# A change to a kernel

A Trainium2 kernel in raw Bass. Each change is traced through the code before it is run; then its result is given, and at the end why.

## The inputs

From the reference program:

~~~python
D_MODEL = 1024
BATCH = 1
SEQ = 512
DEPTH = 2
HEAD_DIM = 64
N_HEADS_A = 8
N_HEADS_B = 8
N_KV_HEADS_B = 2
DILATED_BRANCHES = ((128, 1), (512, 4), (2048, 16))
WINDOW_B = 128
REL_BUCKETS = 32
REL_MAX_DIST = 1024
N_REL_HEADS = N_HEADS_A + N_HEADS_B
D_ATTN_IN = (3 * N_HEADS_A + N_HEADS_B + 2 * N_KV_HEADS_B) * HEAD_DIM
D_ATTN_OUT = (N_HEADS_A + N_HEADS_B) * HEAD_DIM
RWKV_HEAD = 64
RWKV_HEADS = D_MODEL // RWKV_HEAD
DECAY_LORA = 64
AAA_LORA = 64
GATE_LORA = 128
D_FF = 4 * D_MODEL
N_ATTN_LAYERS = (DEPTH + 1) // 2
N_RWKV_LAYERS = DEPTH // 2
NORM_EPS = 1e-6
GN_EPS = 64e-5
NEG_INF = -1e30
F32 = jnp.float32
DEPTH_2 = 1
PLE_DIM = 256
S5_WIDTH = 512
S5_GROUP = 16
S5_GROUPS = S5_WIDTH // S5_GROUP
S5_STATE = 64
S5_DT_MIN = 1e-3
S5_DT_MAX = 1e-1
LRU_WIDTH = 1280
LRU_HEADS = 10
LRU_HEAD_DIM = LRU_WIDTH // LRU_HEADS
LRU_C = 8.0
CONV_WIDTH = 4
IN_COLS = 2 * S5_WIDTH + 2 * LRU_WIDTH + 2 * D_MODEL
_drawn_inputs = setup_inputs
def setup_inputs(seed=0):
    out = dict(first_inputs(seed))
    for name, value in second_inputs(seed + 1).items():
        if name != "x":
            out[name + "_2"] = value
    return out
def setup_inputs(seed=0):
    import zlib
    import numpy as np
    out = dict(_drawn_inputs(seed))
    spreads = {}
    factors = {'attn_sink': 8.0,
     'rk_gn_b': 4.613,
     'rk_w1': 5.709,
     'rk_w2': 6.013,
     's5_a_re_2': 64.0,
     's5_a_im_2': 37.576,
     's5_log_dt_2': 45.056,
     's5_b_re_2': 52.864,
     's5_b_im_2': 54.632,
     's5_c_re_2': 52.768,
     's5_c_im_2': 51.952,
     'conv_b_2': 5.697,
     'lru_b_a_2': 44.761,
     'lru_b_x_2': 8.0,
     'g_post_2': 2.849}
    for name, (base, spread) in spreads.items():
        noise = np.random.default_rng([zlib.crc32(name.encode()), seed]).standard_normal(out[name].shape)
        drawn = base * np.exp(spread * noise) if base else spread * noise
        out[name] = __import__('jax').numpy.asarray(drawn.astype(out[name].dtype))
    for name, factor in factors.items():
        out[name] = (out[name] * factor).astype(out[name].dtype)
    return out
~~~

## The kernel

This version passes the check below. Parts that the changes do not touch are left out, as marked.

~~~python
from contextlib import ExitStack
import numpy as np
import concourse.bass as bass
from concourse import mybir
P = 128
SEQ = 512
D = 1024
DT = D // P
FF = 4 * D
FT = FF // P
HEAD = 64
NORM_EPS = 1e-6
GN_EPS = 64e-5
NEG = -1e30
ARENA = 30800
# ... lines 16 to 24 left out
XT = S5W // P
LRUW = 1280
LT = LRUW // P
CONV = 4
# ... lines 29 to 36 left out
SINK_AT = 4
PAD = SEQ + 2
LPAD = SEQ + CONV - 1
F32 = mybir.dt.float32
F32R = mybir.dt.float32r
ALU = mybir.AluOpType
ACT = mybir.ActivationFunctionType
AX = mybir.AxisListType
DENSE = [
    ("qk", 13, DT), ("v", 5, DT), ("attn_out", DT, DT),
    ("up0a", FT // 2, DT), ("down0a", DT, FT // 2), ("up0b", FT // 2, DT), ("down0b", DT, FT // 2),
    ("r", DT, DT), ("lora_w", 1, DT), ("k", DT, DT), ("lora_a", 1, DT), ("lora_g", 2, DT), ("rv", DT, DT), ("o", DT, DT),
# ... lines 49 to 55 stand in the diff
    for name, n, k in DENSE:
        first_block[name], first_tile[name] = len(last_tile), tile
        units = n * k
        for b in range(-(-units // UPB)):
            last = min(units, (b + 1) * UPB) - 1
            last_tile.append(tile + last // k + 1)
            split += name in SPLIT
            split_count.append(split)
        tile += n
    return first_block, first_tile, last_tile, split_count
FIRST_BLOCK, FIRST_TILE, LAST_TILE, SPLIT_COUNT = plan()
SHAPE = {name: (n, k) for name, n, k in DENSE}
NBLOCKS = len(LAST_TILE)
IN_TILES = ([("s5x", x) for x in range(XT)] + [("lrux", x) for x in range(LT)] + [("gs", x) for x in range(DT)]
            + [("gl", x) for x in range(DT)] + [("s5g", x) for x in range(XT)] + [("lrug", x) for x in range(LT)])
IN_COLUMN = {"s5x": 0, "s5g": XT, "lrux": 2 * XT, "lrug": 2 * XT + LT, "gs": 2 * XT + 2 * LT, "gl": 2 * XT + 2 * LT + DT}
# ... lines 72 to 77 left out
GATED = 2 * DT + XT + LT
# ... lines 79 to 85 left out
for _name, _n in [("norm_g", 8 * DT), ("mu_prev", 6 * DT), ("mu_next", 6 * DT), ("k_k", DT), ("k_a", DT),
                  ("r_k", DT), ("gn_w", DT), ("gn_b", DT), ("w0", 2 * DT), ("a0", 2 * DT), ("g_pre", DT),
                  ("g_post", DT), ("a_re", ST), ("a_im", ST), ("log_dt", ST), ("s5_d", XT),
                  ("conv_w", CONV * LT), ("conv_b", LT), ("b_a", LT), ("b_x", LT), ("lam", LT),
# ... lines 90 to 141 left out
def program(nc, t, out):
    ctx = ExitStack()
    with ctx:
# ... lines 145 to 147 left out
        def sem(name):
            if name not in sems:
                sems[name] = ctx.enter_context(nc.semaphore(name))
            return sems[name]
        def rounded(name, buf, width, first=0, dtype=F32R):
            return nc.alloc_sbuf_tensor_at(name, [P, width], dtype, offset=nc.lookup_mloc(buf).addr + 4 * first)
        ring = sb("ring", RING * BLOCK)
        ring_lo = rounded("ring_lo", ring, RING * BLOCK)
# ... lines 156 to 158 left out
        u_lo = rounded("u_lo", u, DT * PAD)
# ... lines 160 to 164 left out
        der = sb("der", 6 * DT + DT + 8 * ST + 2 * LT)
        s5c = sb("s5c", ST * 2 * 32)
        arena = sb("arena", ARENA)
# ... lines 168 to 170 left out
        top = [0]
        def take(width):
            a = arena[:, top[0]:top[0] + width]
            top[0] += width
            assert top[0] <= ARENA, top[0]
            return a
        def take_rounded(name, width):
            take(width)
            return rounded(name, arena, width, top[0] - width)
        def take_parts(name, width):
            value, low = take(width), rounded(name + "_lo", arena, width, top[0] - width)
            return value, low, take_rounded(name + "_hi", width)
        def bank(b, width=SEQ):
            return ps[:, b * SEQ:b * SEQ + width]
        def tile(buf, i):
            return buf[:, bass.ts(i, SEQ)]
# ... lines 187 to 206 left out
        SP4, SP8 = 56 + 8 * ST, 56 + 8 * ST + LT
        def derived(at, n=1):
            return der[:, at:at + n]
        wbuf = take(DT * SEQ)
        stage0 = top[0]
        qT = take(DT * SEQ)
        kT = take(5 * SEQ)
        vtok = take(4 * 640)
        attnT = take(DT * SEQ)
        bias = [take(SINK_W) for _ in range(4)]
        s_sb = [take(SINK_AT + SEQ) for _ in range(4)]
        p_sb = [take(SINK_AT + SEQ) for _ in range(4)]
# ... lines 219 to 223 left out
        attnT_lo = rounded("attnT_lo", arena, DT * SEQ, bias0 - DT * SEQ)
        attnT_hi = rounded("attnT_hi", arena, DT * SEQ, top[0] - DT * SEQ)
        s5_in = arena[:, bias0:bias0 + ST * 64]
        s5_t = [arena[:, bias0 + ST * (64 + 32 * n):bias0 + ST * (96 + 32 * n)] for n in range(2)]
        tmp0 = bias0 + ST * 128
        top[0] = stage0
        mid, mid_lo, mid_hi = take_parts("mid", FT // 2 * SEQ)
        mlp_u_hi = take_rounded("mlp_u_hi", DT * SEQ)
        relu = [take(SEQ) for _ in range(2)]
        turn_a, turn_b = [take(SEQ) for _ in range(2)], [take(SEQ) for _ in range(2)]
        turn_cs = [take(2 * SEQ) for _ in range(2)]
        top[0] = stage0
        rT = wbuf
        kk = take(DT * SEQ)
        kTr = take(DT * SEQ)
        vTr = take(DT * SEQ)
        lo_w, lo_a = take(SEQ), take(SEQ)
        lo_g = [take(SEQ) for _ in range(2)]
        lora2 = take(6 * P)
        pair0 = top[0]
        mixb = [take(DT * SEQ) for _ in range(2)]
        top[0] = pair0
        ring_hi_values = rounded("ring_hi_values", ring_hi, RING * BLOCK, dtype=F32)
        of_u, of_ring, of_ring_hi = [[b[:, n * SEQ:(n + 1) * SEQ] for n in range(RING * BLOCK // SEQ)]
                                     for b in (u, ring, ring_hi_values)]
        over_mixes = [take(SEQ) for _ in range(2 * DT)]
        beside = [take(SEQ) for _ in range((ARENA - top[0]) // SEQ - 1)] + [rstd[:, :]]
# ... lines 251 to 260 left out
        o_sb, dev = beside[2:4], beside[4:6]
        st_p = [take(CH) for _ in range(2)]
        p_end = [[take(NCH) for _ in range(2)] for _ in range(2)]
        def over_pairs(body):
            def of_pair(i):
                return (lambda per, c=0: i * per + c) if 0 <= i < DT else None
            for i in range(DT):
                body(i % 2, of_pair(i), of_pair(i - 1), of_pair(i + 1))
        def pair_tile(buf, n):
            return buf[:, bass.ds(n(SEQ), SEQ)]
        def pair_col(name, n, d=0):
            return cols[:, bass.ds(n(1, COLS[name] + d * DT), 1)]
# ... lines 273 to 282 stand in the diff
        def s5_pair(j, part):
            at = s5_at + (j % 4 * 4 + 2 * part) * SEQ
            return arena[:, at:at + 2 * SEQ]
        table_at = s5_at + 16 * SEQ
        s5_table = [arena[:, table_at + n * 2 * SEQ:table_at + (n + 1) * 2 * SEQ] for n in range(2)]
        s5b = sq
        sgt = free0[0:2]
        conv = [lrux[:, x * LPAD + CONV - 1:(x + 1) * LPAD] for x in range(LT)]
        conv_sum = free0[6:8]
        lru_a = [u[:, n * SEQ:(n + 1) * SEQ] for n in range(DT)] + free0[6:8]
        rate = [tile(wbuf, n) for n in range(DT)] + [sq[:, n * SEQ:(n + 1) * SEQ] for n in range(2)]
        i_t, fb = free0[2:4], free0[4:6]
        pT = s5g[:, 0:2 * SEQ]
# ... lines 296 to 310 left out
        def tmp(n):
            return arena[:, tmp0 + n * ST:tmp0 + (n + 1) * ST]
        y_ready, y_taken = sem("y_ready"), sem("y_taken")
# ... lines 314 to 316 left out
        def _(sp):
# ... lines 318 to 353 left out
            stream(RING, FIRST_BLOCK["attn_out"] - 1)
# ... lines 355 to 363 left out
            stream(FIRST_BLOCK["attn_out"] - 1, FIRST_BLOCK["attn_out"] + RING)
# ... lines 365 to 368 left out
            stream(FIRST_BLOCK["attn_out"] + RING, FIRST_BLOCK["r"] + RING)
# ... lines 370 to 372 left out
            sp.wait_ge(y_ready, FIRST_TILE["r"])
            load_lora2(0)
            stream(FIRST_BLOCK["r"] + RING, FIRST_BLOCK["o"])
# ... lines 376 to 379 left out
            b0, t0 = FIRST_BLOCK["w_in"], FIRST_TILE["w_in"]
            stream(FIRST_BLOCK["o"], b0 + RING)
# ... lines 382 to 391 left out
            for n in range(RING, len(IN_TILES)):
# ... lines 393 to 395 left out
                sp.wait_ge(y_ready, LAST_TILE[b0 + n - RING])
                slot = (b0 + n) % RING
                sp.dma_start(ring[:, slot * BLOCK:(slot + 1) * BLOCK], t["wall"][b0 + n]).then_inc(landed[slot], 16)
            assert loads == ST
            stream(FIRST_BLOCK["lru"], NBLOCKS)
        @block.tensor
        def _(pe):
            def dense(name, rhs, steps=1, rhs_ready=None, after=None, lead=None, midway=None):
                n, k = SHAPE[name]
                per = n // steps
                b0, t0 = FIRST_BLOCK[name], FIRST_TILE[name]
                def product(i, j, x):
                    unit = j * k + x
                    b = b0 + unit // UPB
                    if unit % UPB == 0 or x == 0:
                        if name in SPLIT:
# ... lines 412 to 419 left out
                    if name in SPLIT:
# ... lines 421 to 426 left out
                def bank_free(i, j):
                    if t0 + j >= 2:
                        pe.wait_ge(y_taken, i * per + (t0 + j - 1))
                def step(i):
                    first = 0
                    if lead is not None:
                        first = LEAD
                        for x in range(k):
                            lead(x)
# ... lines 436 to 441 left out
                    for j in range(first, per):
                        bank_free(i, j)
                        for x in range(k):
                            if midway is not None and x == k // 2:
                                midway(j)
# ... lines 447 to 462 left out
            def tile_before(n):
                return lambda j: mean_square(n, j - 1) if j else None
# ... lines 465 to 479 left out
            dense("qk", lambda x: (tile(attn_u_hi, x), u_lo_tile(x)), lead=split_tile(0))
# ... lines 481 to 515 left out
            pe.wait_ge(y_taken, FIRST_TILE["qk"] + DT + 1)
            scores(0)
            t0, b0 = FIRST_TILE["v"], FIRST_BLOCK["qk"]
            for j in range(5):
                pe.wait_ge(y_taken, t0 + j - 1)
                first = SHAPE["qk"][0] * DT + j * DT
                b = b0 + first // UPB
# ... lines 523 to 534 left out
            pe.wait_ge(y_taken, FIRST_TILE["attn_out"])
# ... lines 536 to 545 left out
            dense("attn_out", lambda x: (tile(attnT_hi, x), tile(attnT_lo, x)),
                  rhs_ready=lambda j, x: pe.wait_ge(sem("attn_split"), 2 * (x % 4) + x // 4 + 1) if j == 0 else None,
                  midway=tile_before(1))
            mean_square(1, DT - 1)
            def mlp(n, first_norm):
                def up(part, **kw):
                    dense(f"up{n}{part}", lambda x: (tile(mlp_u_hi, x), u_lo_tile(x)), **kw)
                def down(half, **kw):
                    dense(f"down{n}{'ab'[half]}", lambda x: (tile(mid_hi, x), tile(mid_lo, x)), rhs_ready=lambda j, x: (
                        pe.wait_ge(sem("mid_split"), FT * n + FT // 2 * half + x + 1) if j == 0 else None), **kw)
                up("a", lead=split_tile(n + 1, first_norm))
                down(0, steps=4)
                up("b", steps=2)
                down(1, midway=tile_before(first_norm + 1))
# ... lines 560 to 590 left out
            for m, (name, _) in enumerate(MIXES):
# ... lines 592 to 598 left out
                if name in ("r", "k", "lora_g"):
                    dense(name, lambda x: tile(mixb[m % 2], x), lead=mix_ready)
                else:
                    dense(name, lambda x: tile(mixb[m % 2], x), rhs_ready=mix_once)
            pe.wait_ge(y_taken, FIRST_TILE["o"])
# ... lines 604 to 646 left out
            def pair(parity, n, prev, nxt):
                F = feats[parity]
# ... lines 649 to 651 left out
                    each_crossed(A[d], F[d]["be"], F[d]["al"]).then_inc(sem("scores_ready"), 1)
# ... lines 653 to 682 left out
                        each_half(B[d], R[d]["TT"], R[d]["X"], l, 1 - d).then_inc(sem("dt_ready"), 1)
# ... lines 684 to 776 left out
            dense("o", lambda x: tile(rT, x), lead=last_outputs, midway=tiles_before)
# ... lines 778 to 781 left out
            def s5_in(p):
# ... lines 783 to 786 left out
                pe.wait_ge(y_taken, FIRST_TILE["w_in"] + p // 2 + 1)
# ... lines 788 to 813 left out
            dense("w_in", lambda x: (tile(in_u_hi, x), u_lo_tile(x)), lead=split_tile(3), after=s5_slot)
            t0, b0 = FIRST_TILE["lru"], FIRST_BLOCK["lru"]
            for n in range(2 * LT):
                pe.wait_ge(y_taken, t0 + n - 1)
                if n % UPB == 0:
                    b = b0 + n // UPB
                    pe.wait_ge(landed[b % RING], 16 * (b // RING + 1))
                at = ((b0 + n // UPB) % RING) * BLOCK + n % UPB * P
                pe.wait_ge(sem("conv_ready"), n // 2 + 1)
                nc.tensor.matmul(bank((t0 + n) % 2), ring[:, at:at + P], conv[n // 2], start=True, stop=True
                                 ).then_inc(y_ready, 1)
            dense("glu", lambda x: tile(s5x, x),
                  rhs_ready=lambda j, x: pe.wait_ge(sem("gelu_ready"), x + 1) if j == 0 else None)
            dense("w_bs", lambda x: tile(s5g, x),
# ... lines 828 to 840 stand in the diff
                if n % 2 == 0 and x >= 2:
                    act.wait_ge(sem("sq_used"), DT * n + x - 1)
                nc.scalar.activation(square_tile(n, x), src, ACT.Square).then_inc(sem("sq_ready"), 1)
            def split_high(b, i=0, step=0):
                slot = slice(b % RING * BLOCK, (b % RING + 1) * BLOCK)
                act.wait_ge(landed[b % RING], i * (16 * step // RING) + 16 * (b // RING + 1))
                nc.scalar.activation(ring_hi[:, slot], ring[:, slot], ACT.Copy).then_inc(sem("weights_high"), 1)
            def split_u_high(n, u_hi):
                for x in range(DT):
                    act.wait_ge(sem("normed"), normed_before(n) + x + 1)
                    nc.scalar.activation(tile(u_hi, x), u_tile(x), ACT.Copy).then_inc(sem("u_high"), 1)
# ... lines 852 to 858 left out
            def pre_norm(n):
                for x in range(DT):
                    if n == 0:
                        act.wait_ge(sem("x_loaded"), 16)
                    else:
                        act.wait_ge(sem("h_ready"), (n // 2 - 1) * DT + x + 1)
                    if n in FOLDED:
                        g = col("norm_g", n * DT + x)
                        nc.scalar.activation(tile(mlp_u_hi, x), tile(h, x), ACT.Copy, scale=g).then_inc(sem("u_high"), 1)
# ... lines 868 to 870 left out
            def take_out(name, n, dst=wbuf, splits=0, splits_next=False):
                for x in range(DT):
                    if splits_next and x >= DT - AHEAD:
                        split_high(FIRST_BLOCK[name] + x + AHEAD)
                    if splits and x + AHEAD < DT + splits:
                        split_high(FIRST_BLOCK[name] + x + AHEAD)
                    act.wait_ge(y_ready, FIRST_TILE[name] + x + 1)
                    squares(n, x, bank((FIRST_TILE[name] + x) % 2))
                    nc.scalar.activation(tile(dst, x), bank((FIRST_TILE[name] + x) % 2), ACT.Copy).then_inc(y_taken, 1)
                    if x == DT - 2:
                        load_root()
                root_mean(n)
            def take_tile(name, x, dst, func=ACT.Copy, **kw):
                act.wait_ge(y_ready, FIRST_TILE[name] + x + 1)
                nc.scalar.activation(dst, bank((FIRST_TILE[name] + x) % 2), func, **kw).then_inc(y_taken, 1)
# ... lines 886 to 891 left out
            for x in range(3, DT):
                squares(0, x, tile(h, x))
                if x < 3 + AHEAD + 1:
                    split_high(x - 3)
# ... lines 896 to 902 left out
            nc.scalar.activation(tmp(10)[:, 0:LT], tmp(9)[:, 0:LT], ACT.Exp, scale=-1.0).then_inc(sem("lam_exp"), 1)
            nc.scalar.activation(tmp(1), derived(TH_, ST), ACT.Sin).then_inc(sem("s5_exp"), 1)
            nc.scalar.activation(tmp(2), derived(TH_, ST), ACT.Sin, scale=0.5).then_inc(sem("s5_exp"), 1)
            for x in range(DT):
                if x:
                    split_high(x + AHEAD)
# ... lines 909 to 911 left out
                act.wait_ge(y_ready, FIRST_TILE["qk"] + x + 1)
                nc.scalar.activation(by_block(tile(qT, x))[:, :, ::-1], by_block(bank((FIRST_TILE["qk"] + x) % 2)), ACT.Copy,
                                     scale=float(HEAD) ** -0.5).then_inc(y_taken, 1)
            for x in range(5):
                split_high(DT + x + AHEAD)
                take_tile("qk", DT + x, tile(kT, x))
            for x in range(5):
                split_high(DT + 5 + x + AHEAD)
# ... lines 920 to 934 left out
            def turned(n):
# ... lines 936 to 938 left out
                nc.scalar.activation(pt_sb[n % 4][:, 0:key_width(n)], bank(4 + n % 2, key_width(n)), ACT.Copy
                                     ).then_inc(sem("pt_taken"), 1)
            def output_high(idx):
                act.wait_ge(sem("o_ready"), 4 * (idx + 1))
                nc.scalar.activation(by_block(tile(attnT_hi, idx // 2 + idx % 2 * 4)), head_output(idx), ACT.Copy
# ... lines 944 to 953 left out
            take_out("attn_out", 1, splits=AHEAD)
            def turn_table(j):
# ... lines 956 to 965 left out
                nc.scalar.activation(c, c, ACT.Copy, scale=-2.0, bias=1.0).then_inc(sem("table_step"), 1)
                act.wait_ge(sem("table_step"), 4 * j + 4)
                act.dma_start(tables_dram[j], cs).then_inc(sem(f"table_stored_{j % 2}"), 16)
            def mlp(n, first_norm):
                split_high(FIRST_BLOCK[f"up{n}a"] + AHEAD)
                pre_norm(first_norm)
                def positive(j, i=0):
                    t0 = FIRST_TILE[f"up{n}{'ab'[j // (FT // 2)]}"] + j % (FT // 2)
                    act.wait_ge(y_ready, i * 8 + (t0 + 1))
                    act.wait_ge(y_taken, i * 8 + (t0 - 1))
                    nc.scalar.activation(relu[j % 2], bank(t0 % 2), ACT.Relu).then_inc(sem("relu_ready"), 1)
                def mid_high(j, i=0):
                    act.wait_ge(sem("mid_ready"), i * 8 + (n * FT + j + 1))
                    at = bass.ds(i * (8 * SEQ) + j % (FT // 2) * SEQ, SEQ)
                    nc.scalar.activation(mid_hi[:, at], mid[:, at], ACT.Copy).then_inc(sem("mid_high"), 1)
                for half, part in enumerate("ab"):
                    b0 = FIRST_BLOCK[f"up{n}{part}"]
                    if half == 0:
                        for j in range(LEAD):
                            positive(j)
                        for j in range(FT // 2):
                            if j:
                                split_high(b0 + j + AHEAD)
# ... lines 989 to 991 left out
                    else:
                        with act.Fori(0, 2) as i:
                            for j in range(8):
                                split_high(b0 + j + AHEAD, i, 8)
                                positive(FT // 2 + j, i)
                                mid_high(FT // 2 + j, i)
                    t0, b0 = FIRST_TILE[f"down{n}{part}"], FIRST_BLOCK[f"down{n}{part}"]
                    for x in range(DT):
                        for b in range(b0 + 2 * x + AHEAD, b0 + 2 * x + 2 + AHEAD):
                            if half == 0 or n == 1 or b < b0 + 2 * DT:
                                split_high(b)
                        if half == 0:
                            act.wait_ge(y_ready, t0 + x + 1)
                            nc.scalar.activation(tile(wbuf, x), bank((t0 + x) % 2), ACT.Copy).then_inc(y_taken, 1)
# ... lines 1006 to 1008 left out
                        else:
                            act.wait_ge(y_taken, t0 + x + 1)
# ... lines 1011 to 1017 left out
            def mix_starts(m):
                name, c = MIXES[m]
                if m >= 2:
                    before = MIXES[m - 2][0]
                    act.wait_ge(y_ready, FIRST_TILE[before] + SHAPE[before][0])
                for x in range(DT):
# ... lines 1024 to 1026 left out
                    nc.scalar.activation(tile(mixb[m % 2], x), u_tile(x), ACT.Copy, scale=der[:, at:at + 1]
# ... lines 1028 to 1036 left out
            def feature(n, F, step, d, b=3):
                act.wait_ge(sem("z_ready"), n(6, 2 * step + d + 1))
                z = bank(4 * d + b)
                if step == 0:
                    nc.scalar.activation(F[d]["al"], z, ACT.Sigmoid, bias=pair_col("w0", n, d)
                                         ).then_inc(sem("z_taken"), 1)
                elif step == 1:
                    nc.scalar.activation(F[d]["be"], z, ACT.Sigmoid, bias=pair_col("a0", n, d)
                                         ).then_inc(sem("z_taken"), 1)
                else:
                    nc.scalar.activation(F[d]["g"], z, ACT.Copy).then_inc(sem("z_taken"), 1)
# ... lines 1048 to 1071 left out
            act.wait_ge(y_taken, FIRST_TILE["lora_g"])
            kk_square(0)
            kk_square(1)
            for x in range(2):
                take_tile("lora_g", x, lo_g[x], ACT.Sigmoid)
# ... lines 1077 to 1103 left out
            def taken(dst, src, name):
                nc.scalar.activation(dst, src, ACT.Copy).then_inc(sem(name), 1)
# ... lines 1106 to 1114 left out
            def pair(parity, n, prev, nxt):
                F, G = feats[parity], feats[1 - parity]
# ... lines 1117 to 1119 left out
                for l in range(1, LEVELS):
# ... lines 1121 to 1123 left out
                    if nxt and l <= 2:
                        features(nxt, G, l - 1, 0)
# ... lines 1126 to 1134 left out
                    if l == 5:
                        act.wait_ge(sem("scores_ready"), n(11, 11))
                        for e in range(2):
                            ins = nc.scalar.activation(of_head(v_u[e], e), of_head(bank(3), e), ACT.Copy)
                        ins.then_inc(sem("v_turned"), 1)
                    if nxt and l in (3, 4):
                        decays(nxt, G, l - 3)
                for j in range(NCH):
# ... lines 1143 to 1145 left out
                    for d in range(2):
                        c = j if d == 0 else NCH - 1 - j
                        act.wait_ge(sem("u_ready"), n(16, 2 * j + d + 1))
                        nc.scalar.activation(v_u[1][0:HEAD, c * CH:(c + 1) * CH], bank(4 * d, 2 * CH)[0:HEAD, CH:2 * CH], ACT.Copy
                                             ).then_inc(sem("u_taken_too"), 1)
                    if nxt and j in (5, 6):
                        if prev:
                            act.wait_ge(sem("dir_gated"), prev(2, 2))
                        feature(nxt, G, 2, j - 5, 1)
# ... lines 1155 to 1165 left out
            take_out("o", 5, kTr, splits_next=True)
            mlp(1, 6)
            split_high(FIRST_BLOCK["w_in"] + AHEAD)
            pre_norm(8)
            split_u_high(8, in_u_hi)
            t0 = FIRST_TILE["w_in"]
            for n, (name, x) in enumerate(IN_TILES):
                if 0 < n < len(IN_TILES) - AHEAD:
                    split_high(FIRST_BLOCK["w_in"] + n + AHEAD)
                act.wait_ge(y_ready, t0 + n + 1)
                src = bank((t0 + n) % 2)
                if name == "s5x":
                    nc.scalar.activation(tile(s5x, x), src, ACT.Copy).then_inc(y_taken, 1)
                elif name == "lrux":
                    nc.scalar.activation(lrux[:, x * LPAD + CONV - 1:(x + 1) * LPAD], src, ACT.Copy).then_inc(y_taken, 1)
                elif name in ("gs", "gl"):
                    nc.scalar.activation(tile(gs if name == "gs" else gl, x), src, ACT.Sigmoid).then_inc(y_taken, 1)
                else:
                    k = n - XT - LT - 2 * DT
                    if k == 0:
                        act.wait_ge(sem("s5_out"), S5_PAIRS)
                    if k >= 2:
                        act.wait_ge(y_taken, t0 + n - 1)
                    nc.scalar.activation(sgt[k % 2], src, ACT.Sigmoid).then_inc(sem("silu_sigmoid"), 1)
# ... lines 1190 to 1193 left out
            t0 = FIRST_TILE["lru"]
            act.wait_ge(y_taken, t0)
            act.wait_ge(sem("gelu_ready"), XT)
            for x in range(LT):
                act.wait_ge(y_ready, t0 + 2 * x + 1)
                nc.scalar.activation(rate[x], bank((t0 + 2 * x) % 2), ACT.Sigmoid, bias=col("b_a", x)).then_inc(y_taken, 1)
                act.wait_ge(y_ready, t0 + 2 * x + 2)
                if x >= 2:
                    act.wait_ge(sem("lru_in"), x - 1)
                nc.scalar.activation(i_t[x % 2], bank((t0 + 2 * x + 1) % 2), ACT.Sigmoid, bias=col("b_x", x)).then_inc(y_taken, 1)
            def decay_rates(first, end):
                for x in range(first, end):
                    act.wait_ge(y_taken, t0 + 2 * x + 1)
                    nc.scalar.activation(lru_a[x], rate[x], ACT.Exp, scale=der[:, SP8 + x:SP8 + x + 1]).then_inc(sem("a_ready"), 1)
                    act.wait_ge(sem("a_ready"), x + 1)
                    nc.scalar.activation(rate[x], rate[x], ACT.Tanh, scale=der[:, SP4 + x:SP4 + x + 1]).then_inc(sem("tanh_ready"), 1)
            def glu_gate(x):
                at = FIRST_TILE["glu"] + 2 * x
# ... lines 1212 to 1218 stand in the diff
            glu_gate(1)
            decay_rates(7, LT)
            glu_gate(2)
            glu_gate(3)
            for x in range(LT):
                act.wait_ge(sem("tanh_ready"), x + 1)
# ... lines 1225 to 1234 stand in the diff
                nc.scalar.activation(sgt[x % 2], bank((FIRST_TILE["gate"] + x) % 2), ACT.Sigmoid).then_inc(y_taken, 1)
            for x in range(DT):
                act.wait_ge(sem("final"), x + 1)
                act.dma_start(out[:, x * SEQ:(x + 1) * SEQ], tile(gl, x)).then_inc(sem("out_stored"), 16)
            act.wait_ge(sem("out_stored"), 16 * DT)
        @block.vector
        def _(dve):
            V_ = nc.vector
            steps = [0]
            def mark(ins):
                steps[0] += 1
# ... lines 1246 to 1256 left out
            def pre_norm(n, g, split=None, u_hi=None):
                inverse_root(n)
                for x in range(DT + 2):
                    if x < DT:
                        scaled(g, x, tile(h, x), u_tile(x))
                    if split is not None and x >= 2:
                        dve.wait_ge(sem("u_high"), split * DT + x - 1)
                        V_.tensor_tensor(u_lo_tile(x - 2), u_tile(x - 2), tile(u_hi, x - 2).bitcast(F32), ALU.subtract
                                         ).then_inc(sem("u_split"), 1)
            def post_norm(n, g, buf=wbuf, split=None):
                inverse_root(n)
                for x in range(DT + 2):
                    if x < DT:
                        scaled(g, x, tile(buf, x), tile(buf, x))
                    if 1 <= x <= DT:
                        dve.wait_ge(sem("normed"), normed_before(n) + x)
                        V_.tensor_tensor(tile(h, x - 1), tile(h, x - 1), tile(buf, x - 1), ALU.add
                                         ).then_inc(sem("h_ready"), 1)
                    if split is not None and x >= 2:
                        dve.wait_ge(sem("u_high"), split * DT + x - 1)
                        V_.scalar_tensor_tensor(out=u_lo_tile(x - 2), in0=tile(h, x - 2),
                                                scalar=col("norm_g", (n + 1) * DT + x - 2),
                                                in1=tile(mlp_u_hi, x - 2).bitcast(F32), op0=ALU.mult, op1=ALU.subtract
                                                ).then_inc(sem("u_split"), 1)
# ... lines 1281 to 1298 left out
            link(TT(derived(PHL, ST), tmp(4), derived(PHH, ST), ALU.subtract))
            lam, y, z, z2, acc = cs("lam", LT), tmp(10)[:, 0:LT], tmp(11)[:, 0:LT], tmp(12)[:, 0:LT], tmp(13)[:, 0:LT]
            STT(out=tmp(9)[:, 0:LT], in0=lam, scalar=-1.0, in1=lam, op0=ALU.mult, op1=ALU.max).then_inc(sem("lam_abs"), 1)
# ... lines 1302 to 1329 left out
            link(TT(tmp(6), tmp(6), tmp(7), ALU.subtract))
# ... lines 1331 to 1339 left out
            link(TT(cout[:, :, 0, :], ca, cb, ALU.subtract))
# ... lines 1341 to 1356 left out
            link(TS(der[:, SP4:SP4 + LT], z2, 4.0, None, ALU.mult))
            link(TS(der[:, SP8:SP8 + LT], z2, -8.0, None, ALU.mult))
# ... lines 1359 to 1385 left out
            def output_low(idx):
                at = idx // 2 + idx % 2 * 4
                dve.wait_ge(sem("attn_high"), idx + 1)
                TT(by_block(tile(attnT_lo, at)), head_output(idx), by_block(tile(attnT_hi, at).bitcast(F32)), ALU.subtract
# ... lines 1390 to 1398 left out
            post_norm(1, ("norm_g", DT), split=1)
            def phase(j):
# ... lines 1401 to 1406 left out
                link(TT(a, a, b, ALU.subtract))
                link(STT(out=a, in0=iota, scalar=der[:, PHL + j:PHL + j + 1], in1=a, op0=ALU.mult, op1=ALU.add))
                link(TS(b, a, ROUND, -ROUND, ALU.add, ALU.add))
                TT(a, a, b, ALU.subtract).then_inc(sem("s5_phase"), 1)
            def mlp(n, first_norm, g):
                def evacuate(part, j, i=0):
                    t0, done = FIRST_TILE[f"up{n}{part}"], n * FT + "ab".index(part) * FT // 2
                    at = bass.ds(i * (8 * SEQ) + j * SEQ, SEQ)
                    dve.wait_ge(sem("relu_ready"), i * 8 + (done + j + 1))
                    TT(mid[:, at], bank((t0 + j) % 2), relu[j % 2], ALU.mult).then_inc(y_taken, 1)
                def middle(part, j, i=0):
                    t0, done = FIRST_TILE[f"up{n}{part}"], n * FT + "ab".index(part) * FT // 2
                    at = bass.ds(i * (8 * SEQ) + j * SEQ, SEQ)
                    dve.wait_ge(y_taken, i * 8 + (t0 + j + 1))
                    TT(mid[:, at], mid[:, at], bank(6), ALU.mult).then_inc(sem("mid_ready"), 1)
                    dve.wait_ge(sem("mid_high"), i * 8 + (done + j + 1))
                    TT(mid_lo[:, at], mid[:, at], mid_hi[:, at].bitcast(F32), ALU.subtract).then_inc(sem("mid_split"), 1)
# ... lines 1424 to 1442 left out
                t0 = FIRST_TILE[f"down{n}b"]
                for x in range(DT):
                    dve.wait_ge(y_ready, t0 + x + 1)
                    TT(tile(wbuf, x), tile(wbuf, x), bank((t0 + x) % 2), ALU.add).then_inc(y_taken, 1)
                post_norm(first_norm + 1, ("norm_g", (g + 1) * DT))
# ... lines 1448 to 1476 left out
            def features(n, F, ends_at, step):
                for d in range(2):
# ... lines 1479 to 1484 left out
                    elif step == 1:
                        dve.wait_ge(sem("decay_scanned"), n(2, d + 1))
                        TT(r["al"], r["ro"], r["al"], ALU.subtract).then_inc(sem("decay_summed"), 1)
# ... lines 1488 to 1519 left out
            def pair(parity, n, prev, nxt):
                F, G = feats[parity], feats[1 - parity]
# ... lines 1522 to 1530 left out
                    placed("TT", 1, "level", d * LEVELS).then_inc(sem("tt_started"), 1)
# ... lines 1532 to 1534 left out
                for l in range(1, LEVELS):
# ... lines 1536 to 1544 left out
                    if nxt and l in (1, 2):
                        features(nxt, G, p_end[1 - parity], l - 1)
# ... lines 1547 to 1558 left out
                    if l == 4:
                        if prev:
                            out_scaled(prev, G)
                            dve.wait_ge(sem("with_bonus"), prev(2, 2))
                            out_gated(prev, G)
                        if nxt:
                            features(nxt, G, p_end[1 - parity], 2)
                for j in range(NCH):
# ... lines 1567 to 1595 left out
                    if nxt and 3 <= j < 6:
                        features(nxt, G, p_end[1 - parity], j)
# ... lines 1598 to 1603 left out
            post_norm(5, ("norm_g", 5 * DT), kTr, split=2)
            mlp(1, 6, 6)
            pre_norm(8, ("g_pre", 0), 3, in_u_hi)
            t0 = FIRST_TILE["w_in"]
            def convolve(x):
                def tap(n):
                    return lrux[:, x * LPAD + n:x * LPAD + n + SEQ]
                part = conv_sum[x % 2]
                dve.wait_ge(y_taken, t0 + XT + x + 1)
                link(TS(part, tap(0), col("conv_w", x), col("conv_b", x), ALU.mult, ALU.add))
                for n in range(1, CONV):
                    ins = STT(out=part if n < CONV - 1 else conv[x], in0=tap(n), scalar=col("conv_w", n * LT + x),
# ... lines 1616 to 1626 left out
            def s5_state(j):
# ... lines 1628 to 1641 left out
                link(TT(va[:, hi], va[:, hi], vb[:, lo], ALU.subtract))
# ... lines 1643 to 1653 left out
                    skip((p - 3) // 2)
            skip(XT - 1)
            dve.wait_ge(sem("conv_zeroed"), 1)
            first = XT + LT + 2 * DT
            for k in range(XT + LT):
                dst = tile(s5g, k) if k < XT else tile(lrug, k - XT)
                dve.wait_ge(sem("silu_sigmoid"), k + 1)
                if k == 0:
                    dve.wait_ge(y_taken, t0 + first)
                TT(dst, bank((t0 + first + k) % 2), sgt[k % 2], ALU.mult).then_inc(y_taken, 1)
                if k < LT:
                    convolve(k)
# ... lines 1666 to 1673 stand in the diff
            for x in range(LT):
                a, b = lru_a[x], fb[x % 2]
                dve.wait_ge(sem("root_ready"), x + 1)
                link(STT(out=b, in0=a, scalar=1.0, in1=rate[x], op0=ALU.add, op1=ALU.mult))
                dve.wait_ge(sem("lru_in"), x + 1)
                TT(b, b, conv[x], ALU.mult).then_inc(sem("lru_b"), 1)
                dve.wait_ge(sem("lru_b"), x + 1)
                link(V_.tensor_tensor_scan(rate[x], a, b, 0.0, ALU.mult, ALU.add))
                TT(tile(lrug, x), tile(lrug, x), rate[x], ALU.mult).then_inc(sem("lru_gated"), 1)
# ... lines 1683 to 1693 stand in the diff
                TT(tile(gl, x), tile(gl, x), sgt[x % 2], ALU.mult).then_inc(sem("gated"), 1)
        @block.gpsimd
        def _(pool):
            G = nc.gpsimd
            up = u[:, :].rearrange("p (t n) -> p t n", t=DT)
            G.memset(up[:, :, 0:1], 0.0).then_inc(sem("pads_zeroed"), 1)
            G.memset(up[:, :, PAD - 1:PAD], 0.0).then_inc(sem("pads_zeroed"), 1)
            def split_low(b, i=0, step=0):
                slot = slice(b % RING * BLOCK, (b % RING + 1) * BLOCK)
                pool.wait_ge(sem("weights_high"), i * step + SPLIT_COUNT[b])
                G.tensor_tensor(ring_lo[:, slot], ring[:, slot], ring_hi[:, slot].bitcast(F32), ALU.subtract
                                ).then_inc(sem("weights_split"), 1)
            def split_stream(first, end):
                assert (end - first) % RING == 0
                with pool.Fori(0, (end - first) // RING) as i:
                    for j in range(RING):
                        split_low(first + j, i, RING)
            for b in range(FIRST_BLOCK["attn_out"] + AHEAD):
                split_low(b)
            pool.wait_ge(sem("s5c_ready"), 1)
            for i in range(4):
                if i:
                    pool.wait_ge(sem("p_ready"), 16 * i)
                for r in range(4):
                    head = i + 4 * (r % 2)
                    G.tensor_copy(s_sb[r][:, SINK_AT - 1:SINK_AT], small[:, 24 + head:25 + head]).then_inc(sem("sink_placed"), 1)
            for b in range(FIRST_BLOCK["attn_out"] + AHEAD, FIRST_BLOCK["up0a"]):
                split_low(b)
            split_stream(FIRST_BLOCK["up0a"], FIRST_BLOCK["r"])
            def stage_v(n):
                G.tensor_copy(v_st, pair_tile(vTr, n)).then_inc(sem("v_staged"), 1)
            def features(n, F, step):
                for d in range(2):
                    r = F[d]
                    if step == 0:
                        pool.wait_ge(sem("kd_factor"), n(2, d + 1))
                        G.tensor_tensor(r["kd"], r["kd"], pair_tile(kTr, n), ALU.mult).then_inc(sem("kd_ready"), 1)
                        G.tensor_tensor(r["be"], r["be"], pair_tile(kk, n), ALU.mult).then_inc(sem("rate_kk"), 1)
                    else:
                        pool.wait_ge(sem("decays_ready"), n(6, 3 * (d + 1)))
                        pool.wait_ge(sem("rate_kk"), n(2, d + 1))
                        G.tensor_tensor(r["be"], r["be"], r["ka"], ALU.mult).then_inc(sem("be_ready"), 1)
                        pool.wait_ge(sem("be_ready"), n(2, d + 1))
                        pool.wait_ge(sem("kd_ready"), n(2, d + 1))
                        G.tensor_tensor(r["ka"], r["ka"], r["kd"], ALU.mult).then_inc(sem("features_p"), 1)
            def units(name, d):
                eye = const("eye", 0, CH).unsqueeze(1).to_broadcast([P, NCH, CH])
                G.tensor_copy(chunks(R[d][name]), eye).then_inc(sem("t_filled" if name == "T" else "tt_filled"), 1)
            def pair(parity, n, prev, nxt):
                def level_mask(l, d):
                    G.tensor_tensor(chunks(R[d]["LM"]), chunks(R[d]["L"]), mask("level", d * LEVELS + l), ALU.mult
# ... lines 1745 to 1767 left out
            pool.wait_ge(y_taken, FIRST_TILE["o"])
            stage_v(first)
            for name in ("TT", "T"):
                for d in range(2):
                    units(name, d)
            over_pairs(pair)
            split_stream(FIRST_BLOCK["up1a"], FIRST_BLOCK["w_in"])
            pool.wait_ge(y_ready, FIRST_TILE["w_in"])
            G.memset(lrux.rearrange("p (t n) -> p t n", t=LT)[:, :, 0:CONV - 1], 0.0).then_inc(sem("conv_zeroed"), 1)
            split_stream(FIRST_BLOCK["w_in"], FIRST_BLOCK["lru"])
            for x in range(LT):
                pool.wait_ge(y_taken, FIRST_TILE["lru"] + 2 * x + 2)
                G.tensor_tensor(conv[x], conv[x], i_t[x % 2], ALU.mult).then_inc(sem("lru_in"), 1)
# ... lines 1781 to 1786 stand in the diff
def units(w):
    k, n = w.shape
    return w.reshape(k // P, P, n // P, P).transpose(2, 0, 1, 3)
def columns(a):
    return np.ascontiguousarray(a.reshape(-1, P).T)
def tiles(a):
    return np.ascontiguousarray(a.reshape(-1, P, a.shape[1]).transpose(1, 0, 2).reshape(P, -1))
def lay_out(**inputs):
    a = {n: np.asarray(v) for n, v in inputs.items()}
    zeros = np.zeros
    wi, wo = a["attn_w_in"][0], a["attn_w_out"][0]
    na = 8 * HEAD
    order = np.concatenate([np.arange(HEAD) + HEAD * hd for pair in range(4) for hd in (pair, pair + 4)])
    qk = np.concatenate([wi[:, 0:na], wi[:, 3 * na:4 * na][:, order], wi[:, na:2 * na], wi[:, 4 * na:4 * na + P]], axis=1)
# ... lines 1801 to 1803 left out
    glu = a["w_glu_2"][0]
    glu = np.concatenate([glu[:, o + x * P:o + (x + 1) * P] for x in range(XT) for o in (S5W, 0)], axis=1)
    lru = np.stack([w[0, n] for n in range(LT) for w in (a["lru_w_a_2"], a["lru_w_x_2"])])[:, None]
    w_in = units(a["w_in_2"][0])
    parts = {"qk": units(qk), "v": units(v), "attn_out": units(wo),
             "lora_w": units(both(a["rk_w1"])), "lora_a": units(both(a["rk_a1"])), "lora_g": units(both(a["rk_g1"])),
             "r": units(a["rk_w_r"][0]), "k": units(a["rk_w_k"][0]), "rv": units(a["rk_w_v"][0]), "o": units(a["rk_w_o"][0]),
             "w_in": np.stack([w_in[IN_COLUMN[name] + x] for name, x in IN_TILES]), "glu": units(glu), "w_bs": units(a["w_bs_2"][0]), "lru": lru,
             "w_bl": units(a["w_bl_2"][0]), "w_out": units(a["w_out_2"][0]), "ple": units(a["w_ple_2"][0]),
             "gate": units(a["w_ple_gate_2"][0])}
    half = FF // 2
    for n in range(2):
        for part, at in (("a", slice(0, half)), ("b", slice(half, FF))):
            parts[f"up{n}{part}"], parts[f"down{n}{part}"] = units(a["mlp_w1"][n][:, at]), units(a["mlp_w2"][n][at])
    wall = zeros((NBLOCKS, P, UPB, P), np.float32)
    for name, n, k in DENSE:
        w = parts[name].reshape(n * k, P, P)
        for x in range(0, n * k, UPB):
            some = w[x:x + UPB]
            wall[FIRST_BLOCK[name] + x // UPB][:, 0:len(some)] = some.transpose(1, 0, 2)
# ... lines 1824 to 1831 left out
    fields = {"norm_g": a["norm_g"], "mu_prev": a["rk_mu_prev"], "mu_next": a["rk_mu_next"], "k_k": a["rk_k_k"],
              "k_a": a["rk_k_a"], "r_k": a["rk_r_k"], "gn_w": a["rk_gn_w"], "gn_b": a["rk_gn_b"], "w0": a["rk_w0"],
              "a0": a["rk_a0"], "g_pre": a["g_pre_2"], "g_post": a["g_post_2"], "a_re": a["s5_a_re_2"],
# ... lines 1835 to 1863 left out
~~~

## The check

Each version is built for the chip and then run in the instruction-level simulator with its race detector on. The run must end, and the outputs must be finite and agree with the reference within bounds. A version can fail by a data race, a semaphore race, a deadlock, NaN or inf, wrong values, a read of memory that it has not written, or a refusal by the build. The simulator fills memory that was never written with NaN and refuses most reads of bytes that still belong to an earlier tile.

## Change 1, to the kernel above

~~~diff
--- before.py
+++ after.py
@@ -49,7 +49,8 @@
     ("up1a", FT // 2, DT), ("down1a", DT, FT // 2), ("up1b", FT // 2, DT), ("down1b", DT, FT // 2),
     ("w_in", 2 * XT + 2 * LT + 2 * DT, DT), ("lru", 2 * LT, 1), ("glu", 2 * XT, XT), ("w_bs", DT, XT), ("w_bl", DT, LT), ("w_out", DT, DT), ("ple", DT, PLE // P), ("gate", DT, DT),
 ]
-SPLIT = {"qk", "v", "attn_out", "w_in", "up0a", "down0a", "up0b", "down0b", "up1a", "down1a", "up1b", "down1b"}
+SPLIT = {"qk", "v", "attn_out", "w_in", "up0a", "down0a", "up0b", "down0b", "up1a", "down1a", "up1b", "down1b",
+         "w_out", "ple", "gate"}
 def plan():
     first_block, first_tile, last_tile, split_count = {}, {}, [], []
     tile = split = 0
@@ -273,10 +274,14 @@
         top[0] = stage0
         in_u_hi = rounded("in_u_hi", arena, DT * SEQ)
         s5x = take(XT * SEQ)
+        gs_lo = rounded("gs_lo", arena, DT * SEQ, top[0])
         gs = take(DT * SEQ)
         gl = take(DT * SEQ)
+        late = arena[:, top[0]:top[0] + DT * SEQ]
         lrux = take(LT * LPAD)
+        take(-LT * LPAD % 8)
         s5_at = top[0]
+        pT_lo, pT_hi = rounded("pT_lo", arena, 2 * SEQ, top[0]), rounded("pT_hi", arena, 2 * SEQ, top[0] + 2 * SEQ)
         s5g = take(XT * SEQ)
         lrug = take(LT * SEQ)
         free0 = [take(SEQ) for _ in range((ARENA - top[0]) // SEQ)]
@@ -828,13 +833,17 @@
                   rhs_ready=lambda j, x: pe.wait_ge(sem("s5_gated"), x + 1) if j == 0 else None)
             dense("w_bl", lambda x: tile(lrug, x),
                   rhs_ready=lambda j, x: pe.wait_ge(sem("lru_gated"), x + 1) if j == 0 else None)
-            dense("w_out", lambda x: tile(gs, x),
-                  rhs_ready=lambda j, x: pe.wait_ge(sem("merged"), x + 1) if j == 0 else None, midway=tile_before(9))
+            dense("w_out", lambda x: (tile(in_u_hi, x), tile(gs_lo, x)),
+                  rhs_ready=lambda j, x: pe.wait_ge(sem("merged_split"), x + 1) if j == 0 else None, midway=tile_before(9))
             mean_square(9, DT - 1)
-            pe.wait_ge(sem("p_loaded"), 16)
-            dense("ple", lambda x: pT[:, x * SEQ:(x + 1) * SEQ])
-            dense("gate", lambda x: tile(h, x),
-                  rhs_ready=lambda j, x: pe.wait_ge(sem("h_ready"), 4 * DT + x + 1) if j == 0 else None)
+            pe.wait_ge(sem("p_split"), 1)
+            dense("ple", lambda x: (tile(pT_hi, x), tile(pT_lo, x)))
+            def h_parts(x):
+                if x < DT - 2:
+                    pe.wait_ge(sem("h_split_pool"), x + 1)
+                else:
+                    pe.wait_ge(sem("h_split_dve"), x - DT + 3)
+            dense("gate", lambda x: (tile(in_u_hi, x), tile(gs_lo, x)), lead=h_parts)
         @block.scalar
         def _(act):
             def squares(n, x, src):
@@ -1212,7 +1221,7 @@
                 act.wait_ge(y_ready, at + 1)
                 if x >= 2:
                     act.wait_ge(sem("s5_gated"), x - 1)
-                nc.scalar.activation(sgt[x % 2], bank(at % 2), ACT.Sigmoid).then_inc(sem("glu_sigmoid"), 1)
+                nc.scalar.activation(sgt[x % 2], bank(at % 2), ACT.Sigmoid).then_inc(y_taken, 1)
             decay_rates(0, 4)
             glu_gate(0)
             decay_rates(4, 7)
@@ -1225,10 +1234,30 @@
                 nc.scalar.activation(rate[x], rate[x], ACT.Sqrt).then_inc(sem("root_ready"), 1)
             act.wait_ge(y_ready, FIRST_TILE["w_bl"])
             act.dma_start(pT, t["p"]).then_inc(sem("p_loaded"), 16)
-            take_out("w_out", 9)
+            b0 = FIRST_BLOCK["w_out"]
+            for x in range(DT):
+                if x == 4:
+                    act.wait_ge(sem("p_loaded"), 16)
+                    nc.scalar.activation(pT_hi[:, :], pT, ACT.Copy).then_inc(sem("p_high"), 1)
+                if x in (6, 7):
+                    split_high(b0 + x - 6)
+                act.wait_ge(sem("merged"), x + 1)
+                nc.scalar.activation(tile(in_u_hi, x), tile(gs, x), ACT.Copy).then_inc(sem("merged_high"), 1)
+            take_out("w_out", 9, late, splits=2)
+            b0 = FIRST_BLOCK["gate"]
             for x in range(DT):
                 take_tile("ple", x, tile(gl, x))
+                if x in (1, 3):
+                    split_high(b0 + x // 2)
             for x in range(DT):
+                act.wait_ge(sem("h_ready"), 4 * DT + x + 1)
+                nc.scalar.activation(tile(in_u_hi, x), tile(h, x), ACT.Copy).then_inc(sem("h_high"), 1)
+                if x == 3:
+                    split_high(b0 + 2)
+            split_high(b0 + 3)
+            for x in range(DT):
+                if x + 4 < DT:
+                    split_high(b0 + x + 4)
                 act.wait_ge(y_ready, FIRST_TILE["gate"] + x + 1)
                 if x >= 2:
                     act.wait_ge(sem("gated"), x - 1)
@@ -1666,8 +1695,8 @@
             t0 = FIRST_TILE["glu"]
             for x in range(XT):
                 dve.wait_ge(y_ready, t0 + 2 * x + 2)
-                dve.wait_ge(sem("glu_sigmoid"), x + 1)
-                TT(sgt[x % 2], bank((t0 + 2 * x + 1) % 2), sgt[x % 2], ALU.mult).then_inc(y_taken, 2)
+                dve.wait_ge(y_taken, t0 + 2 * x + 1)
+                TT(sgt[x % 2], bank((t0 + 2 * x + 1) % 2), sgt[x % 2], ALU.mult).then_inc(y_taken, 1)
                 dve.wait_ge(y_taken, t0 + 2 * x + 2)
                 TT(tile(s5g, x), tile(s5g, x), sgt[x % 2], ALU.mult).then_inc(sem("s5_gated"), 1)
             t0 = FIRST_TILE["w_bs"]
@@ -1683,11 +1712,21 @@
                 if x < DT:
                     dve.wait_ge(y_ready, t0 + x + 1)
                     TT(tile(gs, x), tile(gs, x), bank((t0 + x) % 2), ALU.mult).then_inc(y_taken, 1)
+            def merged_low(x):
+                dve.wait_ge(sem("merged_high"), x + 1)
+                TT(tile(gs_lo, x), tile(gs, x), tile(in_u_hi, x).bitcast(F32), ALU.subtract).then_inc(sem("merged_split"), 1)
             t0 = FIRST_TILE["w_bl"]
             for x in range(DT):
                 dve.wait_ge(y_ready, t0 + x + 1)
                 TT(tile(gl, x), tile(gl, x), bank((t0 + x) % 2), ALU.mult).then_inc(y_taken, 1)
-            post_norm(9, ("g_post", 0))
+                if x >= 2:
+                    merged_low(x - 2)
+            merged_low(DT - 2)
+            merged_low(DT - 1)
+            post_norm(9, ("g_post", 0), late)
+            for x in range(DT - 2, DT):
+                dve.wait_ge(sem("h_high"), x + 1)
+                TT(tile(gs_lo, x), tile(h, x), tile(in_u_hi, x).bitcast(F32), ALU.subtract).then_inc(sem("h_split_dve"), 1)
             t0 = FIRST_TILE["gate"]
             for x in range(DT):
                 dve.wait_ge(y_taken, t0 + x + 1)
@@ -1781,6 +1820,22 @@
             for x in range(DT):
                 pool.wait_ge(y_taken, FIRST_TILE["w_bl"] + x + 1)
                 G.tensor_tensor(tile(gs, x), tile(gs, x), tile(gl, x), ALU.add).then_inc(sem("merged"), 1)
+                if x == 3:
+                    pool.wait_ge(sem("p_high"), 1)
+                    G.tensor_tensor(pT_lo[:, :], pT, pT_hi[:, :].bitcast(F32), ALU.subtract).then_inc(sem("p_split"), 1)
+                if x >= 5 and x < DT - 1:
+                    split_low(FIRST_BLOCK["w_out"] + x - 5)
+            for x in range(2, DT + 2):
+                split_low(FIRST_BLOCK["w_out"] + x)
+            b0 = FIRST_BLOCK["gate"]
+            split_low(b0)
+            split_low(b0 + 1)
+            for x in range(DT - 2):
+                pool.wait_ge(sem("h_high"), x + 1)
+                G.tensor_tensor(tile(gs_lo, x), tile(h, x), tile(in_u_hi, x).bitcast(F32), ALU.subtract
+                                ).then_inc(sem("h_split_pool"), 1)
+            for x in range(2, DT):
+                split_low(b0 + x)
             for x in range(DT):
                 pool.wait_ge(sem("gated"), x + 1)
                 G.tensor_tensor(tile(gl, x), tile(gl, x), tile(h, x), ALU.add).then_inc(sem("final"), 1)
~~~

### Trace

1. Hunks in order.
   - SPLIT gains w_out, ple and gate (SPLIT_COUNT, ring_hi, ring_lo).
   - Layout: gs_lo over gs, `late` over lrux, a pad, pT_lo and pT_hi over s5g.
   - PE: the three products take pairs and wait on merged_split, p_split, h_split_pool and h_split_dve.
   - ACT glu_gate: the increment moves from glu_sigmoid to y_taken.
   - ACT tail: pT_hi, merged_high, split_high calls, w_out taken into `late`, h_high.
   - DVE glu: waits on y_taken and adds 1 instead of 2.
   - DVE tail: merged_low, post_norm on `late`, two h splits.
   - Pool tail: p_split, split_low calls, six h splits.

2. Block counts. One split per tile of eight units in "qk" implies UPB = 8. So w_out has 8 blocks, ple 2 and gate 8, with ple = w_out+8 and gate = w_out+10. `assert (end - first) % RING == 0` with 44 w_in blocks and `16 * step // RING` with step 8 fit RING = 4; that line is left out. The literals fit AHEAD = 2, also left out. Then ACT splits w_out+0,1, then +2..+9 in take_out, then gate 0,1 (x = 1, 3), 2, 3, and 4..7. Pool splits +0 (x=5), +1 (x=6), +2..+9, gate 0,1, then 2..7. Both follow block order, as SPLIT_COUNT requires.

3. Space. wbuf 4096, s5x to 6144, gs to 10240, gl to 14336, lrux (10*515 = 5150) to 19486. `take(-LT * LPAD % 8)` takes 2, giving 19488; s5g to 21536, lrug to 26656. 4144 columns remain, so free0 still has 8 tiles and ends at 30752 of 30800. Anything the left-out lines take from that tail is not visible. `late` ends at 14336+4096 = 18432, inside lrux.

4. Does in_u_hi collide with s5x? `rounded("in_u_hi", arena, DT * SEQ)` has first=0, so it lies on wbuf, not at stage0. wbuf holds `rate` for the LRU. ACT overwrites it only after merged, hence after w_bl tile 0, whose product waited on every lru_gated; rate is dead. Moving w_out's destination to `late` keeps take_out from destroying in_u_hi while PE reads it.

5. The pT parts. pT lies on s5g tiles 0-1 and pT_hi on tiles 2-3. `act.wait_ge(y_ready, FIRST_TILE["w_bl"])` stands after the last w_bs matmul, the reader of s5g. Pool subtracts in place and raises p_split, which PE awaits. Pool is in SBUF throughout. Closed.

6. Can the tail hang? Pool x=3 adds (merged 4), then waits p_high. ACT x=3 needs merged 4, then sets p_high at x=4 before its merged wait. Pool x=5 gives merged 6 and waits for split w_out+0. ACT passes x=5 with merged 6 and splits it at x=6; that block lands once w_bl block 6 is free: unit 55, 55//10+1 = 6 tiles. Pool x=6 gives merged 7; ACT x=7 splits w_out+1, needing 7 w_bl tiles. DVE at x=6 takes its tile before merged_low(4), so those tiles come. No cycle.

7. The gate. ACT splits gate blocks 2 and 3 after taking all ple tiles, when their slots are free. Block 4 needs gate tile 0, and its lead needs six pool and two DVE parts, all fed by ACT's h_high loop, which precedes. At x=2, block 6 needs tile 2; tile 0 was taken by then. At x=3, block 7 needs tile 3, with tile 1 taken. Overwriting in_u_hi and gs_lo follows all of w_out, since ACT waited on every ple tile. Closed.

8. glu_gate. Let T = FIRST_TILE["glu"]. ACT now does `nc.scalar.activation(sgt[x % 2], bank(at % 2), ACT.Sigmoid).then_inc(y_taken, 1)` for tile 2x; DVE does its multiply of tile 2x+1 with `.then_inc(y_taken, 1)`. Does one engine's increment stay ordered against the other's? Earlier, one DVE increment of 2 covered both tiles, after glu_sigmoid.

9. Run it. y_taken = T at the start; PE makes tiles 0 and 1. ACT glu_gate(0) takes tile 0: y_taken = T+1. PE's bank_free for j=2 is `pe.wait_ge(y_taken, i * per + (t0 + j - 1))` = T+1, met now, before DVE has taken tile 1. The bank is tile 0's, so tile 2 itself is safe. PE gives y_ready = T+3.

10. ACT then runs decay_rates(4, 7) and glu_gate(1). The latter waits `y_ready` at T+2+1 = T+3, which is met; the `if x >= 2` wait on s5_gated does not apply. Nothing printed makes it wait for DVE's multiply of tile 1. It adds 1: y_taken may be T+2 through ACT's tile 2 or through DVE's tile 1.

11. Who waits for T+2? PE for j=3: T+3-1 = T+2, meaning that tile 1's bank is free. If ACT's increment meets it, PE writes the bank that DVE is still reading. DVE too: `dve.wait_ge(y_taken, t0 + 2 * x + 2)` at x=0 is T+2 and guards its own sgt[0] result; ACT's increment can meet it before that multiply completes. The Trainium skill, on the Vector engine, says that back-to-back operations do not make a same-engine read-after-write safe without a semaphore.

12. Does a later wait repair it? At x=2 ACT waits s5_gated >= 1, which covers DVE's x=0 only, so tile 4's increment is again unordered with DVE's tile 3. At x=3, s5_gated >= 2 leaves tile 5 open likewise. In a typical timing the six decay activations before glu_gate(1) let DVE finish first, so the values may be right, yet no semaphore carries that order.

13. Weighing. The split tail holds as far as printed. The glu change makes two engines raise y_taken in unordered fashion under waits at T+2, T+4 and T+6. This ambiguity exists on every schedule; the PSUM overlap it permits needs a late DVE. The forecast is a semaphore race reported at the glu waits, ahead of any later fault, with a data race as the second possibility.

Verdict before the run: it fails with a semaphore race (chance of passing: 8 in 100).

### Result

The version failed with a semaphore race.

~~~text
SemaphoreRace: Activation (I-19155) increments semaphore 101:y_taken from 224 to 225 and is not ordered after DVE (I-23290)'s wait for it >= 224, which can be met by DVE (I-23288) (incremented it to 224) and also by this update: on hardware the wait may pass after either.
~~~

## Trying a fix

Steps 8 to 11 already found it. `FIRST_TILE["glu"]` is 222, so 224 is DVE's wait at x=0 after its own increment (I-23288), and Activation's 224 to 225 is `glu_gate(1)`. Activation must first wait for DVE's take of the preceding odd tile.

~~~diff
--- before.py
+++ after.py
@@ -1222,4 +1222,5 @@
                 if x >= 2:
                     act.wait_ge(sem("s5_gated"), x - 1)
+                act.wait_ge(y_taken, at)
                 nc.scalar.activation(sgt[x % 2], bank(at % 2), ACT.Sigmoid).then_inc(y_taken, 1)
             decay_rates(0, 4)
~~~

With `at` = 222 + 2x, each sigmoid now follows all increments counted by DVE's wait at that value, and DVE's next increment already follows the sigmoid. The counts 223 to 230 thus have one order. No cycle appears: DVE's odd tile needs only a bank freed earlier. The `s5_gated` wait still protects `sgt`. The remaining risk is a fault in the split tail, whose block counts and helpers partly rest on left-out lines. Chance of passing: 77 in 100.

The patched version passed the check.

The run passed, so it bears out the cause and the wait; it was not on a chip. The patch cures the fault and keeps both single increments. The price is that Activation may not take an even tile before DVE takes the odd one before it. At x = 0 the added wait is redundant. The forecast's "needs only a bank freed earlier" is wrong: DVE also waits for that pair's sigmoid, `dve.wait_ge(y_taken, t0 + 2 * x + 1)`.

## Why change 1 failed

The message and the patched run both fit this rule: a wait on a count is ambiguous where it can also be met by an increment that it did not count, in place of one that it counted, and that increment is ordered neither after the wait nor after the increments that it counted. In the original kernel the sigmoid raised `glu_sigmoid`, and over the glu tiles DVE alone raised `y_taken`, by 2.

On a chip, an early pass would let DVE read `sgt[0]` before its own write lands, which the Trainium skill's Vector page says can be stale. PE's wait for the same count could also let tile 3 enter a bank still being read. Such a timing was not run; six decay activations make it rare.

The trace in hindsight. Steps 9 to 11 decided it, and they hold. Step 2's values of 8 units per block, RING 4 and AHEAD 2 were inferred from printed uses, since the lines that set them are left out, and steps 6 and 7 use them; step 3 leaves the tail past free0 open. The patched version leaves the split tail untouched and passes, so the doubts on layout, deadlock and the gate in steps 3 to 7 are settled for the simulator. The second possibility named, the bank overlap behind PE's wait at T+2, is absent from the patched version: ACT's tile 2 increment now follows DVE's tile 1 increment.

To carry over. When a second engine starts incrementing a counting semaphore that one engine alone used to raise over that stretch, check for each wait value that every increment which the wait does not count is ordered after the wait or after the increments that it does count, especially in first trips that a guard such as `if x >= 2` exempts.
